# A change to a kernel

A Trainium2 kernel in Tile. Each change is traced through the code before it is run; then its result is given, and at the end why.

## The reference

~~~python
import numpy as np
def setup_inputs():
    batch, n_heads, seq_t, seq_s, channels = 8, 12, 512, 512, 64
    return {
        "x": np.random.randn(batch, n_heads, seq_t, channels).astype(np.float32),
        "y": np.random.randn(batch, n_heads, seq_s, channels).astype(np.float32),
    }
def reference(x: np.ndarray, y: np.ndarray) -> np.ndarray:
    return np.einsum('bhtc,bhsc->bhts', x, y).astype(np.float32)
import numpy as _np_drawn
_drawn = setup_inputs
def setup_inputs():
    _np_drawn.random.seed(105514959)
    return _drawn()
~~~

## The kernel

This version passes the check below.

~~~python
from contextlib import ExitStack
import concourse.bass as bass
import concourse.tile as tile
from concourse import bass_utils, mybir
from concourse._compat import with_exitstack
@with_exitstack
def kernel_body(
    ctx: ExitStack,
    tc: tile.TileContext,
    x: bass.AP,
    y: bass.AP,
    out: bass.AP,
):
    nc = tc.nc
    B, H, T, C = x.shape
    _, _, S, _ = y.shape
    P = 128
    G = 16
    Q = P // G
    R = T // Q
    NG = B * H // G
    NH = 2 * NG
    V = G // 4
    K = 8
    E = R // K
    D = 32
    SLOTS = 5
    N = K * S
    SINGLE = 2 * V
    SHARED = V * NH - V
    fp32 = mybir.dt.float32
    bf16 = mybir.dt.bfloat16
    u32 = mybir.dt.uint32
    COPY = mybir.ActivationFunctionType.Copy
    assert C == 2 * D and S == T and R == 2 * D and Q * V == D
    assert N == R * C and NG > 2
    xf, yf, of = (a.rearrange("b h t c -> (b h t c)") for a in (x, y, out))
    xv, yv = (a.rearrange("(g p n) -> g p n", p=P, n=N) for a in (xf, yf))
    ov = of.rearrange("(o u h q n) -> o h q u n", u=2, h=V, q=Q * E, n=N)
    ow = of.rearrange("(o a j q n) -> o j q a n", a=4, j=2, q=Q * E, n=N)
    def buffer(name, width, dtype):
        return nc.alloc_sbuf_tensor(name, [P, width], dtype)[:, :]
    pairs = [buffer(f"pair{i}", 2 * N, fp32) for i in range(3)]
    slots = [p[:, j * N:(j + 1) * N] for p in pairs for j in range(2)]
    extra = slots[SLOTS]
    xks = [
        extra[:, :N // 2].bitcast(bf16) if i == 1 else buffer(f"xk{i}", R * C, bf16)
        for i in range(NG - 1)
    ]
    ybs = [
        [
            extra[:, (2 + h) * N // 4:(3 + h) * N // 4].bitcast(u32)
            if i == 1 else buffer(f"yb{h}{i}", R // 2 * D, u32)
            for i in range(NG - 1 + h)
        ]
        for h in range(2)
    ]
    xbs = [buffer(f"xb{half}", K * E * D, u32) for half in range(2)]
    xTs = [buffer(f"xT{i}", K * D * E, u32) for i in range(2)]
    yTs = [buffer(f"yT{i}", D * R // 2, u32) for i in range(2)]
    pms = [nc.alloc_psum_tensor(f"pm{i}", [P, 4, S], fp32)[:, :, :] for i in range(2)]
    engines = {"act": nc.scalar, "dve": nc.vector, "pool": nc.gpsimd, "pe": nc.tensor, "sp": nc.sync}
    sems, ticks, snaps, writer, readers = {}, {}, {}, {}, {}
    known, own = {e: {} for e in engines}, {e: {} for e in engines}
    def need(name, points, told=True):
        best = {}
        for p, v in points:
            if known[name].get(p, 0) < v:
                best[p] = max(best.get(p, 0), v)
        for p, v in list(best.items()):
            if any(snaps[q, w].get(p, 0) >= v for q, w in best.items() if q != p):
                del best[p]
        for p, v in best.items():
            if told:
                engines[name].wait_ge(sems[p], v)
            known[name][p] = v
            for q, w in snaps[p, v].items():
                known[name][q] = max(known[name].get(q, 0), w)
    def promise(name, reads, writes):
        points = [writer[r] for r in (*reads, *writes) if r in writer]
        points += [v for w in writes for v in readers.get(w, ())]
        if name == "pool" and name in ticks:
            points.append((name, ticks[name]))
        return points
    def record(name, p, step, reads, writes, queue=False):
        at = (p, ticks.get(p, 0) + step)
        ticks[p] = at[1]
        if not queue:
            own[name][p] = at[1]
        snaps[at] = {**known[name], **own[name], p: at[1]}
        for r in reads:
            readers.setdefault(r, []).append(at)
        for w in writes:
            writer[w], readers[w] = at, []
    def signal(p):
        if p not in sems:
            sems[p] = nc.alloc_semaphore(p)
        return sems[p]
    def emit(name, make, reads=(), writes=(), dma=None, by=None, step=1):
        need(name, promise(name, reads, writes))
        p = by or name
        if dma is not None:
            p, step = f"dma{dma}", 16
        make().then_inc(signal(p), step)
        record(name, p, step, reads, writes, dma is not None)
    loaded = {}
    places = [0, 1, 2, 3, 4, 0, 1, 2, 3, 4, 1, 3]
    alone = [0, 2, 4, 0, 1, 3, 2, 4]
    heads = [0, 2, 1, 3]
    held = [[("xk", 1)], [("yb", h, 1, ch) for h in range(2) for ch in range(2)]]
    in_front = ["dve", "pool", "dve", "act"]
    def copy(name, dst, src, reads, writes, by=None):
        emit(
            name,
            lambda: nc.scalar.activation(dst, src, COPY)
            if name == "act"
            else engines[name].tensor_copy(dst, src),
            reads,
            writes,
            by=by,
        )
    def both(*ids):
        return [("slot", i, pm) for i in ids for pm in range(2)]
    def place(ap, pattern):
        name = ap.tensor.name
        return mybir.PhysicalAccessPattern(
            ap=pattern, offset=ap.offset, dtype=ap.dtype, memref=name, memsetref=f"{name}_set"
        )
    def transfer(name, dst, src, to=None, of=None):
        to = to or dst.ap
        of = of or [src.ap[0], *[[1, 1]] * (len(to) - len(src.ap)), *src.ap[1:]]
        return engines[name].add_instruction(
            mybir.InstDMACopy(
                name=nc.get_next_instruction_name(),
                engine=engines[name].engine,
                ins=[place(src, of)],
                outs=[place(dst, to)],
                mode="Copy",
                cce_op=mybir.AluOpType.bypass,
                queue={"sp": "qSPDynamicHW", "pool": "qPoolDynamic"}[name],
            )
        )
    def load(n):
        i = loaded[n] = places[n]
        emit(
            "sp",
            lambda: nc.sync.dma_start(slots[i], (yv if n % 2 else xv)[n // 2]),
            writes=both(i),
            dma=i,
        )
    def compress(n):
        i = loaded.pop(n)
        g = n // 2
        if n % 2 == 0:
            xk = g % (NG - 1)
            copy("act", xks[xk], slots[i], both(i), [("xk", xk)])
            return
        ys = slots[i].rearrange("p (r c) -> p r c", c=C)
        for half in range(2):
            b = g % (NG - 1 + half)
            yv2 = ybs[half][b].bitcast(bf16).rearrange("p (j c w) -> p j w c", j=R // 2, w=2)
            for ch in range(2):
                copy(
                    in_front[2 * half + ch],
                    yv2[ch * 64:(ch + 1) * 64],
                    ys[half * 64:(half + 1) * 64, :, ch * D:(ch + 1) * D].rearrange(
                        "p (j w) c -> p j w c", w=2
                    ),
                    both(i),
                    [("yb", half, b, ch)],
                )
    def mix(i, name, part):
        g, half = divmod(i, 2)
        ch, u = divmod(part, 2)
        lo = half * 64 + u * D
        xk = g % (NG - 1)
        xv2 = xbs[half].bitcast(bf16).rearrange("p (k e c u) -> p k e c u", k=K, e=E, u=2)
        copy(
            name,
            xv2[part * D:(part + 1) * D, :, :, :, u],
            xks[xk].rearrange("p (e k c) -> p k e c", e=E, k=K)[lo:lo + D, :, :, ch * D:(ch + 1) * D],
            [("xk", xk)],
            [("xb", half, part)],
        )
    def transposes(i):
        g, half = divmod(i, 2)
        b = g % (NG - 1 + half)
        emit(
            "dve",
            lambda: nc.vector.transpose(
                xTs[half].rearrange("p (k r e) -> p k e r", k=K, e=E),
                xbs[half].rearrange("p (k e c) -> p k e c", k=K, e=E),
            ),
            [("xb", half, part) for part in range(4)],
            [("xT", half)],
        )
        emit(
            "dve",
            lambda: nc.vector.transpose(
                yTs[half].rearrange("p (r j) -> p j r", r=D),
                ybs[half][b].rearrange("p (j c) -> p j c", c=D),
            ),
            [("yb", half, b, ch) for ch in range(2)],
            [("yT", half)],
            by="made",
            step=V,
        )
    def products(half, h, k):
        xT = xTs[half].bitcast(bf16).rearrange("p (k h m) -> p k h m", k=K, h=V)
        yT = yTs[half].bitcast(bf16)
        for j in range(4):
            last = nc.tensor.matmul(
                pms[k // 4][:, j, :], xT[:, k + j, h, :], yT[:, h * S:(h + 1) * S],
                start=True, stop=True,
            )
        return last
    def all_products():
        for p in range(2):
            nc.tensor.nop().then_inc(signal(f"free{p}"), 1)
        with nc.Fori(1, V * NH + 1, 2 * V, engines=[nc.tensor.engine]) as first:
            for half in range(2):
                for j, h in enumerate(heads):
                    at = half * V + j
                    if j == 0:
                        nc.tensor.wait_ge(sems["made"], first + (half * V + V - 1))
                    for p in range(2):
                        nc.tensor.wait_ge(sems[f"free{p}"], first + at)
                        products(half, h, 4 * p).then_inc(signal("pe"), 1)
    def halves(o, s):
        to, mine = ov[o // V, heads[o % V]], slots[s]
        mid, step = N // 2, to.ap[0][0]
        emit("sp", lambda: nc.sync.dma_start(to[:, :, :mid], mine[:, :mid]), reads=both(s), dma=s)
        for b in range(2):
            for u in range(2):
                for p, n, k in ((32 * b, 8, 4), (32 * b + 16, 1, 1), (32 * b + 20, 6, 3), (32 * b + 64, 16, 8)):
                    dst = to[p // 2:p // 2 + n, u, mid:]
                    src = mine[p + u:p + u + 2 * n - 1:2, mid:]
                    dims = [[step * n // k, k], [step, n // k], dst.ap[-1]]
                    emit("pool", lambda: transfer("pool", dst, src, dims), reads=[("slot", s, 1)], dma="pool")
                p = 32 * b + 18 + u
                dst, src = to[p // 2:p // 2 + 1, u, mid:], mine[p:p + 1, mid:]
                four = [[mid // 4, 4], [1, mid // 4]]
                emit(
                    "sp", lambda: transfer("sp", dst, src, [dst.ap[0], *four], [src.ap[0], *four]),
                    reads=[("slot", s, 1)], dma="few",
                )
    def store(o):
        i, j = divmod(o, V)
        if o == SHARED:
            halves(o, (o - SINGLE) // 2 % 3 * 2)
        elif o == SHARED + 1:
            s = (o - SINGLE) // 2 % 3 * 2 + 1
            emit("sp", lambda: nc.sync.dma_start(ov[i, heads[j]], slots[s]), reads=both(s), dma=s)
        elif o < SINGLE:
            s = alone[o]
            emit("sp", lambda: nc.sync.dma_start(ov[i, heads[j]], slots[s]), reads=both(s), dma=s)
        elif o % 2:
            n = (o - SINGLE) // 2 % 3
            emit(
                "sp", lambda: transfer("sp", ow[i, heads[j - 1]], pairs[n]),
                reads=both(2 * n, 2 * n + 1), dma=2 * n,
            )
    def result(o):
        s = alone[o] if o < SINGLE else (o - SINGLE) // 2 % 3 * 2 + o % 2
        ot = slots[s].rearrange("p (r s) -> p r s", s=S)
        for k in range(0, K, 4):
            pm = k // 4
            half = o // V % 2
            reads, writes = [("xT", half), ("yT", half)], [("pm", pm)]
            signal("pe")
            need("pe", promise("pe", reads, writes), told=False)
            record("pe", "pe", 1, reads, writes)
            copy(
                "dve" if o == V * NH - 1 else "act", ot[:, k:k + 4, :], pms[pm],
                [("pm", pm)], [("slot", s, pm), *(held[pm] if s == SLOTS else ())], by=f"free{pm}",
            )
        store(o)
    def prepare(i):
        if i < NH:
            transposes(i)
        if i + 1 < NH:
            for part in range(4):
                mix(i + 1, "dve", part)
    with tc.tile_critical():
        for n in range(SLOTS):
            load(n)
    tc.close()
    tc.compile()
    for p in range(2):
        ticks[f"free{p}"] = 1
    for half, name in enumerate(("dve", "pool")):
        emit(
            name,
            lambda: engines[name].memset(xbs[half], 0.0),
            writes=[("xb", half, part) for part in range(4)],
        )
    for n in range(2 * NG):
        if n == 11:
            result(3)
        compress(n)
        mix(n // 4, "pool", n % 4)
        if n == 4:
            transposes(0)
        if n < 5:
            load(n + SLOTS)
        elif n in (6, 8):
            load(n // 2 + 7)
        if n > 7 and n < 11:
            result(n - 8)
        if n == 9:
            transposes(1)
    prepare(2)
    for o in range(V, V * NH):
        result(o)
        if o % V == V - 1:
            prepare(o // V + 2)
    emit("sp", nc.sync.nop)
    all_products()
    last = f"dma{(V * NH - SINGLE - 2) // 2 % 3 * 2}"
    others = [p for p in sems if p != last]
    need("pool", [(p, ticks[p]) for p in others])
    for p in others:
        nc.gpsimd.sem_clear(sems[p])
    need("pool", [(last, ticks[last])])
    nc.gpsimd.sem_clear(sems[last])
_INS = ['x', 'y']
_OUTS = [((8, 12, 512, 512), 'float32')]
def kernel(**inputs):
    import numpy as _np
    import concourse.bacc as _bacc
    import concourse.tile as _tile
    from concourse import mybir as _mybir
    from concourse.bass_utils import run_bass_kernel_spmd as _run
    nc = _bacc.Bacc("TRN2", target_bir_lowering=False, num_devices=1)
    arrays, args = {}, []
    for name in _INS:
        a = _np.ascontiguousarray(inputs[name])
        if a.dtype.kind in "iu":
            a = a.astype(_np.int64)
        arrays[f"in_{name}_dram"] = a
        args.append(nc.dram_tensor(f"in_{name}_dram", a.shape, _mybir.dt.from_np(a.dtype), kind="ExternalInput").ap())
    for i, (shape, dtype) in enumerate(_OUTS):
        dt = _mybir.dt.from_np(_np.dtype(dtype))
        args.append(nc.dram_tensor(f"out_{i}_dram", shape, dt, kind="ExternalOutput").ap())
    with _tile.TileContext(nc) as tc:
        kernel_body(tc, *args)
    r = _run(nc, [arrays], core_ids=[0])
    got = tuple(r.results[0][f"out_{i}_dram"] for i in range(len(_OUTS)))
    return got[0]
~~~

## The check

Each version is built for the chip and then run in the instruction-level simulator with its race detector on. The run must end, and the outputs must be finite and agree with the reference within bounds. A version can fail by a data race, a semaphore race, a deadlock, NaN or inf, wrong values, a read of memory that it has not written, or a refusal by the build. The simulator fills memory that was never written with NaN and refuses most reads of bytes that still belong to an earlier tile. Tile gives a tile its slot at its first write; tiles of one tag take their slots in the order in which the code first writes them, while other ready work may be reordered; a deadlock over slots is found when the kernel is built.

## Change 1, to the kernel above

~~~diff
--- before.py
+++ after.py
@@ -226,28 +226,42 @@
                     for p in range(2):
                         nc.tensor.wait_ge(sems[f"free{p}"], first + at)
                         products(half, h, 4 * p).then_inc(signal("pe"), 1)
-    def halves(o, s):
+    def shares(o, s):
         to, mine = ov[o // V, heads[o % V]], slots[s]
-        mid, step = N // 2, to.ap[0][0]
-        emit("sp", lambda: nc.sync.dma_start(to[:, :, :mid], mine[:, :mid]), reads=both(s), dma=s)
-        for b in range(2):
-            for u in range(2):
-                for p, n, k in ((32 * b, 8, 4), (32 * b + 16, 1, 1), (32 * b + 20, 6, 3), (32 * b + 64, 16, 8)):
-                    dst = to[p // 2:p // 2 + n, u, mid:]
-                    src = mine[p + u:p + u + 2 * n - 1:2, mid:]
-                    dims = [[step * n // k, k], [step, n // k], dst.ap[-1]]
-                    emit("pool", lambda: transfer("pool", dst, src, dims), reads=[("slot", s, 1)], dma="pool")
-                p = 32 * b + 18 + u
-                dst, src = to[p // 2:p // 2 + 1, u, mid:], mine[p:p + 1, mid:]
-                four = [[mid // 4, 4], [1, mid // 4]]
-                emit(
-                    "sp", lambda: transfer("sp", dst, src, [dst.ap[0], *four], [src.ap[0], *four]),
-                    reads=[("slot", s, 1)], dma="few",
+        step, line = to.ap[0][0], to.ap[1][0]
+        for p, n, k in ((32, 32, 8), (96, 32, 8), (0, 16, 4), (16, 1, 1), (20, 12, 3), (64, 32, 8)):
+            dst, src = to[p // 2:(p + n + 1) // 2], mine[p:p + n]
+            if n > 1:
+                dims = [[step, n], [1, N]]
+            else:
+                dims=[[step,1],[1,N]]
+            emit("pool", lambda: transfer("pool", dst, src, dims), reads=both(s), dma="pool")
+    def again():
+        half, h = SHARED // V % 2, heads[SHARED % V]
+        xT = xTs[half].bitcast(bf16).rearrange("p (k h m) -> p k h m", k=K, h=V)
+        yT = yTs[half].bitcast(bf16)
+        for c in range(3, -1, -1):
+            for j in range(2):
+                last = nc.tensor.matmul(
+                    pms[0][:4 * c + 4, j, :], xT[:, 2 * c + j, h, 16 - 4 * c:20], yT[:, h * S:(h + 1) * S],
+                    start=True, stop=True,
                 )
+        return last
+    def rest():
+        half, part = SHARED // V % 2, N // 4
+        to, mine = ov[SHARED // V, heads[SHARED % V]], xks[0][:16].bitcast(fp32)[:, :part]
+        emit("pe", again, [("xT", half), ("yT", half)], [("pm", 0)])
+        copy("dve", mine.rearrange("p (r s) -> p r s", s=S), pms[0][:16, :2], [("pm", 0)], [("xk", 0)])
+        for i in range(1, 4):
+            dst, src = to[8 + i // 2, i % 2], mine[i::4]
+            emit(
+                "sp", lambda: transfer("sp", dst, src, [[part, 4], [1, part]], list(src.ap)),
+                reads=[("xk", 0)], dma="few",
+            )
     def store(o):
         i, j = divmod(o, V)
         if o == SHARED:
-            halves(o, (o - SINGLE) // 2 % 3 * 2)
+            shares(o, (o - SINGLE) // 2 % 3 * 2)
         elif o == SHARED + 1:
             s = (o - SINGLE) // 2 % 3 * 2 + 1
             emit("sp", lambda: nc.sync.dma_start(ov[i, heads[j]], slots[s]), reads=both(s), dma=s)
@@ -314,8 +328,9 @@
         result(o)
         if o % V == V - 1:
             prepare(o // V + 2)
+    all_products()
+    rest()
     emit("sp", nc.sync.nop)
-    all_products()
     last = f"dma{(V * NH - SINGLE - 2) // 2 % 3 * 2}"
     others = [p for p in sems if p != last]
     need("pool", [(p, ticks[p]) for p in others])
~~~

### Trace

1. The diff, hunk by hunk.
 - `halves` becomes `shares(o, s)`: six Pool-queue DMAs out of slot `s`, DRAM patterns `dims`, semaphore `dmapool`. The SP load of the left half and the four small SP DMAs on `dmafew` go.
 - `again`: eight matmuls into `pms[0]`, reading `xTs` and `yTs`.
 - `rest`: one PE emit, one DVE copy into `xks[0]`, three SP DMAs on `dmafew`.
 - `store` calls `shares` when `o == SHARED`.
 - At the end `all_products()` and `rest()` come before the SP nop.

2. Constants. P=128, Q=8, R=64, NG=6, NH=12, V=4, K=E=8, N=4096, SINGLE=8, SHARED=4*12-4=44. For o=44, `s` is (44-8)//2 % 3 * 2 = 18 % 3 * 2 = 0, so slot 0, and the target is `ov[11, heads[0]]`, head index 0 of block 11.

3. Output layout. `ov` is "(o u h q n) -> o h q u n" with u=2, h=4, q=64, n=4096. Element strides are n: 1, q: 4096, h: 262144, u: 1048576. Hence `to.ap` is [[4096,64],[1048576,2],[1,4096]], and partition p of a slot belongs at q=p//2, u=p%2, as the whole-slot store `dma_start(ov[i, heads[j]], slots[s])` shows. In `shares`, `step`=4096 and `line`=1048576.

4. Which partitions are read? The list gives 32-63, 96-127, 0-15, 16, 20-31 and 64-95. Partitions 17, 18 and 19 are left to `rest`. The source side is complete and disjoint.

5. `rest`, index check. `again` runs c=3,2,1,0. For c=3 the stationary columns are 4:20, 16 output rows, k=6+j; for c=0 columns 16:20, four rows, k=j. Rows 16..19 land at partitions 4c..4c+3, and the later, shorter matmuls overwrite only rows below, so partition 4c+i ends with row 16+i for k=2c and 2c+1. `mine[i::4]` takes four partitions, 1024 fp32 each. `[[part, 4], [1, part]]` writes 4096 consecutive elements at `to[8 + i // 2, i % 2]`: i=1 gives q=8,u=1 (17), i=2 gives q=9,u=0 (18), i=3 gives q=9,u=1 (19). These three rows are right.

6. `rest`, ordering. Does `again` overwrite `pms[0]` before its last reader? The emit on PE declares `writes=[("pm", 0)]`, and the readers list holds the last copy, the DVE copy of o=47 on `free0`, tick 1+48=49. `promise` adds it and `need` issues `wait_ge(free0, 49)` after the loop. The DVE copy then waits for `pe` at 97 (96 in the loop plus one). TensorE matmuls start and complete in program order according to the Trainium skill's TensorE page, so the single increment on the last one covers all eight. `xks[0]` is 4096 bf16, 2048 fp32, so 1024 fits; its last readers are `mix` copies listed under ("xk", 0), and the three SP DMAs wait for the new write. `xTs[1]` and `yTs[1]` still hold i=11, since `prepare` transposes nothing past NH. This part closes.

7. Cleanup. `dmafew`, `pe` and `free0` all have ticks recorded before `others` is waited for; clears follow the waits. `last` is (48-8-2)//2 % 3 * 2 = 2, `dma2`, the store of o=46/47. Nothing new is missed here.

8. Now the destination of `shares`. The code is `dims = [[step, n], [1, N]]` with dst offset at `to[p // 2, 0, 0]`. `transfer` passes `dims` as the whole pattern of the output, so the shape of `dst` no longer counts. `line` and `k` are never used. Does a step of 4096 over n rows reach u=1? No: it walks consecutive q at u=0.
 - (32,32): q 16..47, u=0.
 - (96,32): q 48..79, u=0.
 - (0,16): q 0..15, u=0.
 - (16,1): q 8, u=0, correct on its own.
 - (20,12): q 10..21, u=0.
 - (64,32): q 32..63, u=0.
 For the first one slot partition 33 goes to q=17,u=0 rather than q=16,u=1.

9. Consequences for the rows. At u=1 only q=8 and q=9 are written, by `rest`; the other 62 rows of u=1 in this head are written by nobody. At u=0, q 8 is written by two DMAs, q 16..21 by two, q 32..47 by two, and q 48..63 by two. `rest`'s row q=9,u=0 also falls inside (0,16). The (96,32) DMA runs past q=63; with h stride 64*4096, q 64..79 is head 1, q 0..15 at u=0.

10. Are the overlapping writes ordered? Each is `emit("pool", ..., reads=both(s), dma="pool")` with no `writes`. `promise` then gives the writers of slot 0 and the Pool compute tick, never a `dmapool` value, so no wait stands between the six. The Trainium skill's DMA page says that two DMAs through one engine or queue may finish their writes out of order, and that only the completion semaphore orders them. So six DMAs in flight write common DRAM rows without order.

11. Crossing queues. Head 1 of block 11 is stored with o=47: `transfer("sp", ow[i, heads[j - 1]], pairs[n])`, j=3, `heads[2]`=1, covering heads 1 and 3. That SP DMA waits for the slot copies only, not for `dmapool`. The (96,32) DMA writes head 1 rows 0..15 at the same time. The row-18 DMA of `rest` likewise waits only for ("xk", 0) and collides with (0,16) at q=9.

12. Shapes at build. Source and destination both count n*4096 elements; `of` becomes [partition, [1, 4096]] with no inserted unit dims. The addresses stay inside `out`: block 11, u=0, head 1 is before the end of the tensor. Nothing on these lines calls for a refusal.

13. Weighing. Two faults come from one line: unordered overlapping writes to DRAM, present on every schedule because no wait exists, and wrong or unwritten output rows, seen only once outputs are compared. The race detector meets the first during the run. The forecast is a data race on the output tensor, with wrong or unwritten rows behind it.

Verdict before the run: it fails with a data race (chance of passing: 2 in 100).

### Result

The version failed with a data race.

~~~text
RaceCondition: Single-core race (core 0)
WRITE(out_0_dram) without proper synchronization with prior op WRITE(out_0_dram) that updates dmapool to 48, but this WRITE only waited on dmapool >= 0. Both are SDMA packets (numbered per (queue, engine) ring, over the whole run, in the order their producers registered them): prior is packets on SWDGE queue 0 (qPoolDynamic) engines 0,1,2,3,4,5,6,7,8,9,10,11,12,13,14,15 (#2 on engine 0); current is packets on SWDGE queue 0 (qPoolDynamic) engines 0,1,2,3,4,5,6,7,8,9,10,11,12,13,14,15 (#3 on engine 0): the two DMAs spray these bytes over their engines differently (or the simulator does not know  [cut]
Prior Instruction I-564 :  PL DMACopy out=[dt.float32@out_0_dram_set+23068672:[[4096, 16], [1, 4096]]] in=[dt.float32@pair0_set:[[8192, 16], [1, 4096]]] queue=qPoolDynamic mode=Copy oob_is_err=True cce_op=AluOpType.bypass single_packet=False ant_dge_precooked=False  update:S[dmapool]+=16
Current Instruction I-565 :  PL DMACopy out=[dt.float32@out_0_dram_set+23101440:[[4096, 1], [1, 4096]]] in=[dt.float32@pair0_set+131072:[[8192, 1], [1, 4096]]] queue=qPoolDynamic mode=Copy oob_is_err=True cce_op=AluOpType.bypass single_packet=False ant_dge_precooked=False  update:S[dmapool]+=16
~~~

## Trying a fix

Steps 8 to 10 found it: I-564 is `(0, 16, 4)`, bringing `dmapool` to 48, and I-565 is `(16, 1, 1)`, offset 32768 further, at q=8. The message is cut. `dims` must split partitions into q and u, using `line`; this makes every destination disjoint.

~~~diff
--- before.py
+++ after.py
@@ -233,5 +233,5 @@
             dst, src = to[p // 2:(p + n + 1) // 2], mine[p:p + n]
             if n > 1:
-                dims = [[step, n], [1, N]]
+                dims = [[step, n // 2], [line, 2], [1, N]]
             else:
                 dims=[[step,1],[1,N]]
~~~

Each even `n` now covers n/2 values of q at both u; with `(16, 1, 1)` and the three rows of `rest`, all 128 rows are written once, inside head 0, so no waits are needed between them. The three-dimensional pattern resembles that of `ow`. The engine spread changes, with `k` still unused, but disjoint bytes do not depend on it. The remaining risk is `rest`, whose bitcast source and late PE work the first race may have hidden. Chance of passing: 85 in 100.

The patched version passed the check.

The run confirms that with `[[step, n // 2], [line, 2], [1, N]]` the writes no longer conflict and the output agrees, though the patched version was not run on a chip. The patch cures the fault by its addresses: no wait was added, and `shares`, `again` and `rest` all stay. It gives up nothing that worked, but `k` remains unused, so the counts listed for it do not shape the transfers. The code shows no other place to mend.

## Why change 1 failed

The deciding rule comes from the message and the Trainium skill's DMA page: writes of two DMAs on one queue are not ordered by the queue, even within one ring, and a wait on the completion semaphore orders them. DMAs that nothing orders need disjoint destinations.

Before the change, `halves` gave them that: its `dst` fixed `u`, and its entries covered separate ranges of q in the right half.

A chip would be harmed: row q 8 could keep either DMA's data, and most rows are misplaced or unwritten whatever the order.

The trace in hindsight. The forecast of a data race was right. Steps 8 and 10 decided it: consecutive q at u=0, and no `dmapool` wait.

Step 1 is false in "The SP load of the left half": `nc.sync.dma_start(to[:, :, :mid], mine[:, :mid])` stores the slot to DRAM.

Step 9's list of doubly written rows omits q 10 to 15, shared by `(0, 16, 4)` and `(20, 12, 3)`.

The 62 unwritten u=1 rows, the run into head 1 and the `rest` collision at q 9 follow from the code; the message does not reach them. The patched version has none of them: its q stays below 64, both u are covered, and `rest` alone writes slot rows 17 to 19.

To carry over. When a DMA's destination is a hand-written pattern, list the rows each transfer writes, with the partition-to-row order of the source, and check that the destinations of transfers issued with no wait on one another stay disjoint.
